# A change to a kernel

A Trainium2 kernel in Tile. Each change is traced through the code before it is run; then its result is given, and at the end why.

## The reference

~~~python
import jax, jax.numpy as jnp
from jax import lax
import numpy as np
D_MODEL = 2048
BATCH = 1
SEQ = 256
DEPTH = 2
N_MEM = 256
NUM_MIXERS = 2
N_A = (DEPTH + 1) // 2
N_B = DEPTH // 2
MIX_WIDTH = (3 * D_MODEL) // 4
XA_HEADS = 4
XA_WIDTH = D_MODEL - MIX_WIDTH
XA_DIM = XA_WIDTH // XA_HEADS
HGRN_HEAD_DIM = 128
HGRN_HEADS = MIX_WIDTH // HGRN_HEAD_DIM
GLA_HEADS = 4
GLA_KEY_WIDTH = MIX_WIDTH // 2
GLA_DK = GLA_KEY_WIDTH // GLA_HEADS
GLA_DV = MIX_WIDTH // GLA_HEADS
GLA_GATE_RANK = 16
GLA_GATE_NORMALIZER = 16.0
CHUNK = 64
D_FF = ((8 * D_MODEL // 3 + 255) // 256) * 256
EPS = 1e-6
HGRN_IN = 4 * MIX_WIDTH + XA_WIDTH
GLA_IN = 2 * GLA_KEY_WIDTH + 2 * MIX_WIDTH + GLA_GATE_RANK + XA_WIDTH
kernel_name = "hgrn2_gla_interleaved_memxattn_trunk"
def _rmsnorm(x, gain):
    xf = x.astype(jnp.float32)
    y = xf * lax.rsqrt(jnp.mean(xf * xf, axis=-1, keepdims=True) + EPS)
    return (y * gain.astype(jnp.float32)).astype(x.dtype)
def _split_heads(t, n_heads):
    return t.reshape(t.shape[:-1] + (n_heads, t.shape[-1] // n_heads))
def _chunk_gated_linear_attention(q, k, v, log_a):
    b, t, h, dk = q.shape
    dv = v.shape[-1]
    n = t // CHUNK
    def to_chunks(u):
        return u.reshape(b, n, CHUNK, h, u.shape[-1]).transpose(1, 0, 3, 2, 4)
    mask = jnp.tril(jnp.ones((CHUNK, CHUNK), dtype=bool))
    def step(state, inp):
        qc, kc, vc, gc = inp
        cum = jnp.cumsum(gc, axis=2)
        inter = jnp.einsum('bhtd,bhde->bhte', qc * jnp.exp(cum), state)
        diff = cum[:, :, :, None, :] - cum[:, :, None, :, :]
        decay = jnp.exp(jnp.where(mask[:, :, None], diff, -jnp.inf))
        scores = jnp.einsum('bhtd,bhsd,bhtsd->bhts', qc, kc, decay)
        intra = jnp.einsum('bhts,bhse->bhte', scores, vc)
        last = cum[:, :, -1, :]
        new_state = jnp.exp(last)[..., None] * state + jnp.einsum(
            'bhsd,bhse->bhde', kc * jnp.exp(last[:, :, None, :] - cum), vc)
        return new_state, inter + intra
    s0 = jnp.zeros((b, h, dk, dv), jnp.float32)
    _, out = lax.scan(step, s0, (to_chunks(q), to_chunks(k), to_chunks(v), to_chunks(log_a)))
    return out.transpose(1, 0, 3, 2, 4).reshape(b, t, h, dv)
def _gated_head_norm(o, gain, gate_raw, n_heads):
    of = o * lax.rsqrt(jnp.mean(o * o, axis=-1, keepdims=True) + EPS) * gain.astype(jnp.float32)
    gate = jax.nn.silu(_split_heads(gate_raw.astype(jnp.float32), n_heads))
    y = of * gate
    return y.reshape(y.shape[:2] + (n_heads * y.shape[-1],))
def _hgrn2_mixer(hn, w_in, lb, onorm):
    f32 = jnp.float32
    proj = hn @ w_in
    q, f, i, g, xq = jnp.split(proj, [MIX_WIDTH, 2 * MIX_WIDTH, 3 * MIX_WIDTH, 4 * MIX_WIDTH], axis=-1)
    f = lb + (1.0 - lb) * jax.nn.sigmoid(f.astype(f32))
    log_f = jnp.log(f)
    k = 1.0 - f
    q = jax.nn.silu(q.astype(f32))
    o = _chunk_gated_linear_attention(
        _split_heads(q, HGRN_HEADS), _split_heads(k, HGRN_HEADS),
        _split_heads(i.astype(f32), HGRN_HEADS), _split_heads(log_f, HGRN_HEADS))
    y = _gated_head_norm(o, onorm, g, HGRN_HEADS)
    return y.astype(hn.dtype), xq
def _gla_mixer(hn, w_in, w_gk, b_gk, onorm):
    f32 = jnp.float32
    proj = hn @ w_in
    kw, w, r = GLA_KEY_WIDTH, MIX_WIDTH, GLA_GATE_RANK
    q, k, v, g, gk_low, xq = jnp.split(
        proj, [kw, 2 * kw, 2 * kw + w, 2 * kw + 2 * w, 2 * kw + 2 * w + r], axis=-1)
    log_a = jax.nn.log_sigmoid((gk_low @ w_gk + b_gk).astype(f32)) / GLA_GATE_NORMALIZER
    q = q.astype(f32) * (GLA_DK ** -0.5)
    o = _chunk_gated_linear_attention(
        _split_heads(q, GLA_HEADS), _split_heads(k.astype(f32), GLA_HEADS),
        _split_heads(v.astype(f32), GLA_HEADS), _split_heads(log_a, GLA_HEADS))
    y = _gated_head_norm(o, onorm, g, GLA_HEADS)
    return y.astype(hn.dtype), xq
def _memory_attention(xq, mem_n, w_kv):
    f32 = jnp.float32
    k, v = jnp.split(mem_n @ w_kv, 2, axis=-1)
    q = _split_heads(xq, XA_HEADS).astype(f32)
    k = _split_heads(k, XA_HEADS).astype(f32)
    v = _split_heads(v, XA_HEADS).astype(f32)
    s = jnp.einsum('bthd,bmhd->bhtm', q, k) * (XA_DIM ** -0.5)
    p = jax.nn.softmax(s, axis=-1)
    o = jnp.einsum('bhtm,bmhd->bthd', p, v)
    return o.reshape(o.shape[:2] + (XA_WIDTH,)).astype(xq.dtype)
def setup_inputs(seed: int = 0) -> dict:
    key = jax.random.key(seed)
    ks = jax.random.split(key, 20)
    f32 = jnp.float32
    def nrm(k, shape, scale):
        return jax.random.normal(k, shape, f32) * scale
    def gain(k, shape):
        return 1.0 + 0.02 * jax.random.normal(k, shape, f32)
    return {
        "x": jax.random.normal(ks[0], (BATCH, SEQ, D_MODEL), f32),
        "mem": jax.random.normal(ks[1], (BATCH, N_MEM, D_MODEL), f32),
        "norm_mix": gain(ks[2], (DEPTH, D_MODEL)),
        "norm_ffn": gain(ks[3], (DEPTH, D_MODEL)),
        "norm_mem": gain(ks[4], (D_MODEL,)),
        "norm_final": gain(ks[5], (D_MODEL,)),
        "hgrn_w_in": nrm(ks[6], (N_A, D_MODEL, HGRN_IN), D_MODEL ** -0.5),
        "hgrn_lb_logits": nrm(ks[7], (N_A, MIX_WIDTH), 0.5),
        "hgrn_onorm": gain(ks[8], (N_A, HGRN_HEAD_DIM)),
        "gla_w_in": nrm(ks[9], (N_B, D_MODEL, GLA_IN), D_MODEL ** -0.5),
        "gla_w_gk": nrm(ks[10], (N_B, GLA_GATE_RANK, GLA_KEY_WIDTH), GLA_GATE_RANK ** -0.5),
        "gla_b_gk": nrm(ks[11], (N_B, GLA_KEY_WIDTH), 0.01),
        "gla_onorm": gain(ks[12], (N_B, GLA_DV)),
        "w_mem_kv": nrm(ks[13], (DEPTH, D_MODEL, 2 * XA_WIDTH), D_MODEL ** -0.5),
        "w_out": nrm(ks[14], (DEPTH, D_MODEL, D_MODEL), D_MODEL ** -0.5),
        "w_gate_up": nrm(ks[15], (DEPTH, D_MODEL, 2 * D_FF), D_MODEL ** -0.5),
        "w_down": nrm(ks[16], (DEPTH, D_FF, D_MODEL), D_FF ** -0.5),
    }
def reference(x, mem, norm_mix, norm_ffn, norm_mem, norm_final,
              hgrn_w_in, hgrn_lb_logits, hgrn_onorm,
              gla_w_in, gla_w_gk, gla_b_gk, gla_onorm,
              w_mem_kv, w_out, w_gate_up, w_down):
    mem_n = _rmsnorm(mem, norm_mem)
    cs = jnp.cumsum(jax.nn.softmax(hgrn_lb_logits.astype(jnp.float32), axis=0), axis=0)
    lbs = cs - cs[0:1]
    h = x
    for layer in range(DEPTH):
        hn = _rmsnorm(h, norm_mix[layer])
        j = layer // NUM_MIXERS
        if layer % NUM_MIXERS == 0:
            y, xq = _hgrn2_mixer(hn, hgrn_w_in[j], lbs[j], hgrn_onorm[j])
        else:
            y, xq = _gla_mixer(hn, gla_w_in[j], gla_w_gk[j], gla_b_gk[j], gla_onorm[j])
        xa = _memory_attention(xq, mem_n, w_mem_kv[layer])
        h = h + jnp.concatenate([y, xa], axis=-1) @ w_out[layer]
        hn = _rmsnorm(h, norm_ffn[layer])
        gate, up = jnp.split(hn @ w_gate_up[layer], 2, axis=-1)
        h = h + (jax.nn.silu(gate) * up) @ w_down[layer]
    return _rmsnorm(h, norm_final)
_drawn_inputs = setup_inputs
def setup_inputs(seed=0):
    import zlib
    import numpy as np
    out = dict(_drawn_inputs(seed))
    spreads = {}
    factors = {'norm_ffn': 2.727,
     'norm_mem': 8.0,
     'norm_final': 7.528,
     'hgrn_onorm': 4.132,
     'gla_b_gk': 25.355,
     'gla_onorm': 40.937}
    for name, (base, spread) in spreads.items():
        noise = np.random.default_rng([zlib.crc32(name.encode()), seed]).standard_normal(out[name].shape)
        drawn = base * np.exp(spread * noise) if base else spread * noise
        out[name] = __import__('jax').numpy.asarray(drawn.astype(out[name].dtype))
    for name, factor in factors.items():
        out[name] = (out[name] * factor).astype(out[name].dtype)
    return out
~~~

## The kernel

This version passes the check below. Parts that the changes do not touch are left out, as marked.

~~~python
from contextlib import ExitStack
import numpy as np
import concourse.bass as bass
import concourse.tile as tile
from concourse import mybir
from concourse._compat import with_exitstack
F32 = mybir.dt.float32
F32R = mybir.dt.float32r
BF16 = mybir.dt.bfloat16
U8 = mybir.dt.uint8
AF = mybir.ActivationFunctionType
ALU = mybir.AluOpType
AX = mybir.AxisListType
P = 128
T = 256
NT = T // P
D = 2048
KT = D // P
NQ = KT // 4
MIX = 1536
XA = 512
XH = 4
DFF = 5632
GR = 16
DK = 192
DV = 384
EPS = 1e-6
LEVELS = (1, 2, 4, 8, 16, 32, 64)
@with_exitstack
def trunk_kernel(ctx: ExitStack, tc: tile.TileContext, x, mem, norm_mix, norm_ffn, norm_mem,
                 norm_final, hgrn_w_in, hgrn_lb_logits, hgrn_onorm, gla_w_in, gla_w_gk,
                 gla_b_gk, gla_onorm, w_mem_kv, w_out, w_gate_up, w_down, c_ident, c_mask, out):
    nc = tc.nc
    const = ctx.enter_context(tc.tile_pool(name="const", bufs=1))
    wts = ctx.enter_context(tc.tile_pool(name="wts", bufs=1))
    away = ctx.enter_context(tc.tile_pool(name="away", bufs=1, space=bass.MemoryType.DRAM))
    opp = ctx.enter_context(tc.tile_pool(name="opp", bufs=8))
    work = ctx.enter_context(tc.tile_pool(name="work", bufs=1))
    small = ctx.enter_context(tc.tile_pool(name="small", bufs=4))
    psum = ctx.enter_context(tc.tile_pool(name="psum", bufs=8, space=bass.MemoryType.PSUM))
    def bank(name):
        return psum.tile([P, 512], F32, tag="bank", name=name)
    mm_ps = aux_ps = bank
    ident = const.tile([P, P], F32, name="ident")
    nc.scalar.dma_start(out=ident, in_=c_ident)
    mem_v = mem[0].rearrange("(t p) d -> p t d", p=P)
# ... lines 47 to 55 stand in the diff
    prow = work.tile([P, P], F32, tag="scx", name="prow")
    nc.gpsimd.memset(prow, 0.0)
    h = const.tile([P, NT, D], F32, name="h")
    mask = const.tile([P, len(LEVELS) + 1, 64], U8, name="mask")
    mhalf = const.tile([P, 32], F32, name="mhalf")
# ... lines 61 to 66 stand in the diff
    g_mix = [pv[:, 0:16], pv[:, 16:32]]
    g_ffn = [pv[:, 32:48], pv[:, 48:64]]
    g_mem = gm
    g_ho = pv[:, 76:77]
    b_gk = [pv[:, 77:81], pv[:, 81:85]]
    g_go = pv[:, 85:88]
    lbt = const.tile([P, 4, 12], F32, name="lbt")
    lb = lbt[:, 2, :]
    oml = lbt[:, 3, :]
    def load_x(i):
        x_v = x[0].rearrange("(t p) d -> p t d", p=P)
        nc.sync.dma_start(out=h[:, :, i * 512:(i + 1) * 512], in_=x_v[:, :, i * 512:(i + 1) * 512])
    def load_params():
        rows = (
            (0, norm_mix.rearrange("l (k p) -> (l k) p", p=P)),
            (32, norm_ffn.rearrange("l (k p) -> (l k) p", p=P)),
            (64, hgrn_lb_logits[0].rearrange("(k p) -> k p", p=P)),
            (76, hgrn_onorm),
            (85, gla_onorm[0].rearrange("(k p) -> k p", p=P)),
        )
        for r0, src in rows:
            nc.sync.dma_start(out=prow[r0:r0 + src.shape[0], :], in_=src)
        bgk = gla_b_gk[0].rearrange("(h c) -> h c", c=DK)
        nc.sync.dma_start(out=prow[77:81, :], in_=bgk[:, 0:P])
        nc.sync.dma_start(out=prow[81:85, 0:DK - P], in_=bgk[:, P:DK])
        maskf = work.tile([P, len(LEVELS) + 1, 64], F32, tag="Q", name="maskf")
        nc.sync.dma_start(out=maskf, in_=c_mask)
        pp = aux_ps("pp")
        nc.tensor.transpose(out=pp[:, 0:P], in_=prow, identity=ident)
        nc.vector.tensor_copy(pv, pp[:, 0:P])
        nc.gpsimd.tensor_copy(mask, maskf)
        lg = pv[:, 64:76]
        nc.vector.tensor_tensor(out=lbt[:, 0, :], in0=lg, in1=lg, op=ALU.subtract)
        nc.scalar.activation(out=lbt[:, 1, :], in_=lbt[:, 0, :], func=AF.Exp)
        nc.vector.reciprocal(out=lbt[:, 2, :], in_=lbt[:, 1, :])
        nc.vector.tensor_tensor(out=lbt[:, 1, :], in0=lbt[:, 1, :], in1=lbt[:, 2, :], op=ALU.mult)
        nc.vector.tensor_tensor(out=lb, in0=lbt[:, 1, :], in1=lbt[:, 1, :], op=ALU.subtract)
        nc.vector.tensor_scalar(out=oml, in0=lb, scalar1=-1.0, scalar2=1.0, op0=ALU.mult, op1=ALU.add)
    class Engine:
        kept = False
        def __init__(self, engine):
            self.engine = engine
            self.last = self.hold = None
        def __getattr__(self, name):
            func = getattr(self.engine, name)
            def issue(*args, **kwargs):
                ins = func(*args, **kwargs)
                if Engine.kept:
                    tc.keep_in_program_order(ins)
                elif self.hold:
                    tc.add_manual_dep(ins.ins, self.hold, mybir.DependencyInfo(
                        mybir.DependencyClass.NoSync, mybir.DependencyReason.DATA), reason="held")
                self.hold, self.last = None, ins.ins.name
                return ins
            return issue
    pe, ve, ac = Engine(nc.tensor), Engine(nc.vector), Engine(nc.scalar)
    def here():
        return [(e, e.last) for e in (ve, ac)]
    def held(behind, func, *args):
        for e, last in behind:
            e.hold = last
        return func(*args)
    waiting = []
    def due(key, work):
        waiting.append((key, len(waiting), work))
        waiting.sort(key=lambda w: w[0])
    def mark(key):
        while waiting and waiting[0][0] <= key:
            waiting.pop(0)[2]()
    def rstd(ss, n, dim, name):
        v = small.tile([P, 8], F32, tag="rv", name=f"{name}_v")
        r = small.tile([P, 8], F32, tag="rr", name=f"{name}_r")
        ve.tensor_scalar(out=v[:, 0:n], in0=ss, scalar1=1.0 / dim, scalar2=EPS, op0=ALU.mult, op1=ALU.add)
        nc.gpsimd.tensor_tensor(out=r[:, 0:n], in0=v[:, 0:n], in1=mhalf[:, 0:n], op=ALU.pow)
        return r
    def square_sum(src, acc, name):
        junk = work.tile([P, 512], BF16, tag="junk", name=f"junk_{name}")
        ac.activation(out=junk[:, 0:src.shape[1]], in_=src, func=AF.Square, accum_out=acc)
    class Quad:
# ... lines 146 to 150 left out
        def put(self, k, n, ps, gain=None):
            ho = self.h[:, k:k + n, :].rearrange("p k t -> p (k t)")
            lo = self.l[:, k:k + n, :].rearrange("p k t -> p (k t)")
            if gain is None:
                ac.activation(out=ho, in_=ps, func=AF.Copy)
                ve.tensor_tensor(out=lo, in0=ps, in1=ho.bitcast(F32), op=ALU.subtract)
            else:
                ac.activation(out=ho, in_=ps, func=AF.Copy, scale=gain)
# ... lines 159 to 178 left out
    def later(*pieces):
        pending.extend(pieces)
# ... lines 181 to 191 left out
    def new_raw():
        i = n_w[0]
        n_w[0] += 1
        return i, wts.tile([P, 4, 512], F32, tag="raw", name=f"raw{i}", bufs=3)
    def split(src, name, by=2):
# ... lines 197 to 201 left out
        for k in range(0, n, by):
            j = min(k + by, n)
            ac.copy(out=both[:, 0, k:j, 0:m], in_=src[:, k:j, :])
# ... lines 205 to 207 left out
    def weights(w, k0, nk, c0, n):
        i, raw = new_raw()
        m = 1 if i == 0 else nk
        for j in range(0, nk, m):
            nc.sync.dma_start(out=raw[:, j:j + m, 0:n],
                              in_=w[(k0 + j) * P:(k0 + j + m) * P, c0:c0 + n].rearrange("(k p) c -> p k c", p=P))
        return [p for k in range(0, nk, 2) for p in split(raw[:, k:k + 2, 0:n], f"{i}_{k}", 1 if i == 0 else 2)]
    def project(quads, order, w, c0, n, name, parts=None, prep=None, by_tile=None, onto=None, key=None):
# ... lines 216 to 218 left out
            groups = [([qi], range(NT)) for qi in range(len(order))]
        else:
            groups = [(range(len(order)), [t]) for t in range(NT)]
        got = {}
        for qis, ts in groups:
            for qi in qis:
                q = order[qi]
                if prep:
                    prep(q)
                if qi not in got:
                    got[qi] = weights(w, 4 * q, 4, c0, n)
                    if key is not None:
                        mark(key + qi)
                    if onto and qi == 0:
                        for t in range(NT):
                            ac.copy(out=ps[0][t], in_=onto(t))
                for k, (hi, lo) in enumerate(got[qi]):
                    if key is None and (k == 2 or (k == 0 and qi > 0)):
                        step()
                    first = qi == 0 and k == 0 and not onto
                    last = qi == len(order) - 1 and k == 3
                    for t in ts:
                        xh, xl = quads[q].x(k, t)
                        for i, (o, m) in enumerate(parts):
                            acc = ps[i][t][:, 0:m]
                            free = dict(skip_group_check=True) if onto else {}
                            pe.matmul(acc, xh, hi[:, o:o + m], start=first, stop=False, **free)
                            pe.matmul(acc, xh, lo[:, o:o + m], start=False, stop=False, **free)
                            pe.matmul(acc, xl, hi[:, o:o + m], start=False, stop=last, **free)
            if by_tile is not None:
                by_tile(ts[0], ps[0][ts[0]])
        return ps if len(parts) > 1 else ps[0]
    PAIRS = "SSOSSOSB"
    HOMES = (("hq", "hq"),) * 4 + (("F", "K"), ("T", "sc"), ("Q", None), ("v", "gate"))
    FACTORS = {"S": ("x10", "x00", "x01", "x11", "s", "d0", "u", "z"), "O": ("x10", "x00", "x01", "x11", "d0", "d1"),
               "B": ("x10", "x00", "x01", "x11", "s", "d0", "u", "z", "d1")}
    class Forms:
        def __init__(self, p, name):
            self.kind = PAIRS[p]
            self.names = FACTORS[self.kind]
            n = len(self.names)
            th, tl = HOMES[p]
            if tl is None:
                both = work.tile([P, 2, n, P], F32R, tag=th, name=f"{name}hl")
                self.h, self.l = both[:, 0], both[:, 1]
            else:
                pool = opp if th == "hq" else work
                self.h = pool.tile([P, n, P], F32R, tag=th, name=f"{name}h")
                self.l = pool.tile([P, n, P], F32R, tag=tl, name=f"{name}l")
            self.name = name
        def get(self, name):
            i = self.names.index(name)
            return self.h[:, i, :], self.l[:, i, :]
        def put(self, ps, gains):
            g = work.tile([P, 8, P], F32, tag="stg", name=f"{self.name}g", bufs=2)
            for k in range(2):
                ac.activation(out=g[:, 2 * k:2 * k + 2, :], in_=ps[:, 2 * k * P:(2 * k + 2) * P].rearrange(
                    "p (a t) -> p a t", t=P), func=AF.Copy, scale=gains[k])
            tt = ve.tensor_tensor
            def parts(i, j, n):
                ac.copy(out=self.h[:, i:i + n, :], in_=g[:, j:j + n, :])
                tt(out=self.l[:, i:i + n, :], in0=g[:, j:j + n, :], in1=self.h[:, i:i + n, :].bitcast(F32), op=ALU.subtract)
            if self.kind == "O":
                tt(out=g[:, 4:6, :], in0=g[:, 1:3, :], in1=g[:, 0:4:3, :], op=ALU.subtract)
                parts(0, 0, 6)
                return
            ve.scalar_tensor_tensor(out=g[:, 4, :], in0=g[:, 0, :], scalar=-1.0, in1=g[:, 3, :],
                                           op0=ALU.mult, op1=ALU.subtract)
            tt(out=g[:, 5, :], in0=g[:, 1, :], in1=g[:, 0, :], op=ALU.subtract)
            tt(out=g[:, 6, :], in0=g[:, 3, :], in1=g[:, 5, :], op=ALU.subtract)
            tt(out=g[:, 7, :], in0=g[:, 2, :], in1=g[:, 6, :], op=ALU.subtract)
            parts(0, 0, 8)
            if self.kind == "B":
                tt(out=g[:, 4, :], in0=g[:, 2, :], in1=g[:, 3, :], op=ALU.subtract)
                parts(8, 4, 1)
    TIMES = {"S": (1,) * 7, "O": (0, 2, 2, 2, 2, 0, 0), "H": (0, 2, 2, 2, 1, 0, 1)}
    def load_pair(raw, w, p, c0, c1, n):
# ... lines 296 to 301 stand in the diff
                              in_=w[2 * p * P:(2 * p + 2) * P, c:c + n].rearrange("(k p) c -> p k c", p=P))
    def seven(i, raw, between=None):
        n = raw.shape[2]
        tt = ve.tensor_tensor
        b00, = split(raw[:, 0:1, :], f"{i}a")
        b11, b10 = split(raw[:, 2:4, :], f"{i}b")
        if between:
            between()
        tt(out=raw[:, 0:2, :], in0=raw[:, 0:4:2, :], in1=raw[:, 1:2, :].broadcast_to([P, 2, n]), op=ALU.subtract)
        tt(out=raw[:, 2, :], in0=raw[:, 2, :], in1=raw[:, 0, :], op=ALU.add)
        tt(out=raw[:, 3, :], in0=raw[:, 3, :], in1=raw[:, 2, :], op=ALU.subtract)
        t5, t7 = split(raw[:, 0:2, :], f"{i}c")
        t6, t4 = split(raw[:, 2:4, :], f"{i}d")
        return {1: ("x00", b00), 2: ("x01", b10), 3: ("z", b11), 4: ("x11", t4), 5: ("s", t5), 6: ("u", t6), 7: ("d0", t7)}
    def further(g):
        tt = ve.tensor_tensor
        ve.scalar_tensor_tensor(out=g[:, 4, :], in0=g[:, 1, :], scalar=-1.0, in1=g[:, 3, :], op0=ALU.mult, op1=ALU.subtract)
        tt(out=g[:, 5, :], in0=g[:, 0, :], in1=g[:, 1, :], op=ALU.subtract)
        tt(out=g[:, 6, :], in0=g[:, 3, :], in1=g[:, 5, :], op=ALU.subtract)
        tt(out=g[:, 7, :], in0=g[:, 2, :], in1=g[:, 6, :], op=ALU.subtract)
    class Pair:
        MORE = ("s", "d0", "u", "z")
        def __init__(self, name, more):
            self.main = opp.tile([P, 2, 4, P], F32R, tag="hq", name=f"{name}x")
            self.more = opp.tile([P, 2, 4, P], F32R, tag="tq", name=f"{name}m") if more else None
            self.name = name
        def x(self, k, t):
            return self.main[:, 0, 2 * k + t, :], self.main[:, 1, 2 * k + t, :]
        def get(self, name):
            if name in self.MORE:
                i = self.MORE.index(name)
                return self.more[:, 0, i, :], self.more[:, 1, i, :]
            return self.x(int(name[2]), int(name[1]))
        def put(self, ps, gains):
            v = ps.rearrange("p (a t) -> p a t", t=P)
            if self.more is None:
                for k in range(2):
                    a = slice(2 * k, 2 * k + 2)
                    ac.activation(out=self.main[:, 0, a, :], in_=v[:, a, :], func=AF.Copy, scale=gains[k])
                    ve.scalar_tensor_tensor(out=self.main[:, 1, a, :], in0=v[:, a, :], scalar=gains[k],
                                                   in1=self.main[:, 0, a, :].bitcast(F32), op0=ALU.mult, op1=ALU.subtract)
                return
            g = work.tile([P, 8, P], F32, tag="stg", name=f"{self.name}g", bufs=2)
            for k in range(2):
                a = slice(2 * k, 2 * k + 2)
                ac.activation(out=g[:, a, :], in_=v[:, a, :], func=AF.Copy, scale=gains[k])
            further(g)
            for part, j in ((self.main, 0), (self.more, 4)):
                ac.copy(out=part[:, 0], in_=g[:, j:j + 4, :])
                ve.tensor_tensor(out=part[:, 1], in0=g[:, j:j + 4, :], in1=part[:, 0].bitcast(F32), op=ALU.subtract)
    class Pairs:
        def __init__(self, a, b):
            self.pairs = a, b
        def x(self, k, t):
            return self.pairs[k // 2].x(k % 2, t)
    class More:
        def __init__(self, quad, j, tag, name):
            self.x = lambda k, t: quad.x(2 * j + k, t)
            a = slice(2 * j, 2 * j + 2)
            g = work.tile([P, 8, P], F32, tag="stg", name=f"{name}g", bufs=2)
            ve.tensor_tensor(out=g[:, 0:4, :], in0=quad.h[:, a, :].bitcast(F32).rearrange("p k (t c) -> p (k t) c", c=P),
                             in1=quad.l[:, a, :].bitcast(F32).rearrange("p k (t c) -> p (k t) c", c=P), op=ALU.add)
            further(g)
            self.more = (opp if tag == "hq" else work).tile([P, 2, 4, P], F32R, tag=tag, name=f"{name}m")
            ac.copy(out=self.more[:, 0], in_=g[:, 4:8, :])
            ve.tensor_tensor(out=self.more[:, 1], in0=g[:, 4:8, :], in1=self.more[:, 0].bitcast(F32), op=ALU.subtract)
        def get(self, name):
            if name in Pair.MORE:
                i = Pair.MORE.index(name)
                return self.more[:, 0, i, :], self.more[:, 1, i, :]
            return self.x(int(name[2]), int(name[1]))
    class Half:
        def __init__(self, quads, p):
            self.x = lambda k, t: quads[p // 2].x(p % 2 * 2 + k, t)
    def project_two(pairs, plan, w, c0, c1, n, name, give, view=lambda ps: ps, onto=None, prep=None, behind=None,
                    base=0):
        ps, out = {}, []
        if any(c.isdigit() for c in plan):
            order, plan = [base + int(c) for c in plan[::2]], plan[1::2]
        else:
            sevens, plains = iter(range(len(PAIRS))), iter(range(plan.count("S"), len(PAIRS)))
            order = [next(sevens if c == "S" else plains) for c in plan]
        left = {b: plan.count("S") * (b < 8) + 2 * plan.count("-") * (b in (2, 3, 4, 8)) for b in range(1, 9)}
        def product(b, left_factor, right):
            first = b not in ps
            if first:
                ps[b] = bank(f"{name}p{b}")
            left[b] -= 1
            (xh, xl), (hi, lo) = left_factor, right
            acc = ps[b][:, 0:n]
            pe.matmul(acc, xh, hi, start=first, stop=False)
            pe.matmul(acc, xh, lo, start=False, stop=False)
            pe.matmul(acc, xl, hi, start=False, stop=left[b] == 0)
        def add(to, b, other):
            ve.tensor_tensor(out=to, in0=view(ps[b][:, 0:n]), in1=other, op=ALU.add)
        def early():
            l, r = give()
            out.extend((l(0), l(1), r(0), r(1)))
            s0, s1, e1, e0 = out
            ac.copy(out=s0, in_=view(ps[1][:, 0:n]))
            add(e1, 6, s0)
            add(s1, 7, e1)
            add(e0, 5, s1)
            add(e1, 5, e1)
            if onto:
                for to, part in zip(onto, out):
                    ve.tensor_tensor(out=to, in0=to, in1=part, op=ALU.add)
                out[:] = onto
        for at, (p, kind) in enumerate(zip(order, plan)):
            if prep:
                prep(at)
            i, raw = new_raw()
            if kind == "S":
                load_pair(raw, w, p, c0, c1, n)
                todo = held(behind, seven, i, raw[:, :, 0:n]) if behind else seven(i, raw[:, :, 0:n])
                last = at == plan.rindex("S")
                for b in (1, 6, 7, 5, 2, 4, 3) if last else (3, 2, 1, 5, 7, 6, 4):
                    product(b, pairs[p].get(todo[b][0]), todo[b][1])
                if last and at == len(plan) - 1:
                    early()
                elif len(pending) > MANY:
                    step()
                continue
            load_pair(raw, w, p, c0, c1, n)
            b00, b01 = split(raw[:, 0:2, 0:n], f"{i}a", 2 if i else 1)
            b11, b10 = split(raw[:, 2:4, 0:n], f"{i}b")
            if at > 0 and at == plan.rindex("S") + 1:
                early()
            for k, (lf, rt) in enumerate(((b00, b01), (b10, b11))):
                step()
                for b, t, right_factor in ((2, 0, lf), (4, 1, lf), (8, 1, rt), (3, 0, rt)):
                    if b == 8 and len(pending) > MANY:
                        step()
                    product(b, pairs[p].x(k, t), right_factor)
        for to, b in zip(out, (2, 4, 3, 8)):
            add(to, b, to)
    def project_halves(forms, kinds, w, c0, c1, name, key, keep):
        left = {b: sum(TIMES[kind][b - 1] for kind in kinds) for b in range(1, 8)}
        ps = {}
        def product(b, left_factor, right):
            first = b not in ps
            if first:
                ps[b] = bank(f"{name}p{b}")
            left[b] -= 1
            (xh, xl), (hi, lo) = left_factor, right
            pe.matmul(ps[b], xh, hi, start=first, stop=False)
            pe.matmul(ps[b], xh, lo, start=False, stop=False)
            pe.matmul(ps[b], xl, hi, start=False, stop=left[b] == 0)
        for p, kind in enumerate(kinds):
            Engine.kept = keep <= p
            i, raw = new_raw()
            load_pair(raw, w, p, c0, c1, 512)
            x = forms[p].get
            last = p == len(PAIRS) - 1
            if kind == "S":
                todo = seven(i, raw, lambda: mark(key + p))
                for b in (1, 2, 6, 7, 5, 4, 3) if last else (1, 3, 2, 5, 7, 6, 4):
                    product(b, x(todo[b][0]), todo[b][1])
            else:
                b00, b01 = split(raw[:, 0:2, :], f"{i}a")
                mark(key + p)
                b11, b10 = split(raw[:, 2:4, :], f"{i}b")
                todo = [[(2, "x00", b00), (5, "x10", b01), (4, "x10", b00), (3, "d0", b01)]]
                if kind == "O":
                    todo.append([(2, "x01", b10), (5, "x11", b11), (4, "x11", b10), (3, "d1", b11)])
                else:
                    ve.tensor_tensor(out=raw[:, 3, :], in0=raw[:, 3, :], in1=raw[:, 2, :], op=ALU.subtract)
                    e1, = split(raw[:, 3:4, :], f"{i}c")
                    todo.append([(2, "x01", b10), (3, "x01", b11), (7, "x11", b11), (4, "x11", e1)])
                todo = [m for ms in zip(*todo) for m in ms] if last else todo[0] + todo[1]
                for b, f, right in todo:
                    product(b, x(f), right)
            step()
        return ps
    SEVEN = 3
    MANY = 12
    def h_quad(hq, q, gain, ss, name, queue=later, sevens=SEVEN):
        for t in range(NT):
            square_sum(h[:, t, q * 512:(q + 1) * 512], ss[:, t, q:q + 1], f"{name}{q}{t}")
        def turn():
            both = []
            for p in (2 * q, 2 * q + 1):
                both.append(Pair(f"{name}{p}", p < sevens))
                ps = transposes([lambda t, c=(2 * p + k) * P: h[:, t, c:c + P] for k in range(2)], f"tp_{name}{p}")
                both[-1].put(ps, [gain[:, 2 * p + k:2 * p + k + 1] for k in range(2)])
            hq[q] = Pairs(*both)
            hq.setdefault("pairs", {}).update({2 * q: both[0], 2 * q + 1: both[1]})
        queue(turn)
    def h_forms(forms, n, gain, ss, name):
        for t in range(NT):
            square_sum(h[:, t, n * 512:(n + 1) * 512], ss[:, t, n:n + 1], f"{name}{n}{t}")
        def turn(p):
            forms[p] = Forms(p, f"{name}{p}")
            ps = aux_ps(f"tp_{name}{p}")
            turns(ps, [h[:, t, (2 * p + k) * P:(2 * p + k + 1) * P] for t, k in ((1, 0), (0, 0), (0, 1), (1, 1))])
            forms[p].put(ps, [gain[:, 2 * p + k:2 * p + k + 1] for k in range(2)])
        later(lambda: turn(2 * n), lambda: turn(2 * n + 1))
    def h_scale(ss, name):
        red = small.tile([P, NT], F32, tag="hred", name=f"{name}_red")
        ve.reduce_sum(out=red, in_=ss, axis=AX.X)
        return rstd(red, NT, D, name)
    def new_ss(name):
        return small.tile([P, NT, NQ], F32, tag="hss", name=name)
    def add_h(ps, c0, n):
        for t in range(NT):
            hs = h[:, t, c0:c0 + n]
            ve.tensor_tensor(out=hs, in0=ps[t][:, 0:n], in1=hs, op=ALU.add)
    MEM = ("0-1-2-4-3-6-5S7-", "0-1-2-4-3S5S6-7-")
    def more_of(quads, p, tag, name, behind=None):
        pairs = quads["pairs"]
        pairs[p] = held(behind, More, quads[p // 2], p % 2, tag, name) if behind else More(quads[p // 2], p % 2, tag, name)
    def quad_pairs(quads):
        quads["pairs"] = {p: Half(quads, p) for p in range(len(PAIRS))}
# ... lines 515 to 520 stand in the diff
        if q not in seen:
            if q > 0:
                load_mem(q)
            memq[q] = make_quad(Quad("tq", f"mem{q}"), lambda k, t: mtok[q][:, t, k * P:(k + 1) * P],
                                lambda k: g_mem[:, 4 * q + k:4 * q + k + 1])
            for p in (2 * q, 2 * q + 1):
                if f"{p}S" in MEM[0]:
# ... lines 528 to 537 stand in the diff
        return rstd(mred, NT, D, "rm")
    kT, vm = [], []
    for l in range(2):
        kv = side([P, 2, XH * T], f"kv{l}")
        kT.append(kv[:, 0, :].rearrange("p (h t) -> p h t", t=T))
        vm.append(kv[:, 1, :].rearrange("p (m c) -> p m c", c=XA))
        ks = work.tile([P, NT, XA], F32, tag="stg", name=f"ks{l}", bufs=2)
        project_two(memq["pairs"], MEM[l], w_mem_kv[l], 0, XA, XA, f"m{l}",
                    lambda: [lambda t: ks[:, t, :], lambda t: vm[l][:, t, :]], prep=prep_mem if l == 0 else None)
        if l == 0:
            later(*[lambda p=p: more_of(memq, p, "hq", f"mem{p}") for p in range(len(PAIRS))
                    if f"{p}S" in MEM[1] and f"{p}S" not in MEM[0]])
            rm = mem_scale()
            load_params()
            hq, ss, first_turns = {}, new_ss("ss_x"), []
            for q in range(NQ):
                h_quad(hq, q, g_mix[0], ss, "hx", later if q > 1 else first_turns.append)
        for d in (ks, vm[l]):
            for t in range(NT):
                ac.activation(out=d[:, t, :], in_=d[:, t, :], func=AF.Copy, scale=rm[:, t:t + 1])
        def turn_keys(l=l, ks=ks):
            for j in range(2):
                tp = transposes([lambda t, c=2 * j + i: ks[:, t, c * P:(c + 1) * P] for i in range(2)], f"tk{l}{j}")
                ve.tensor_copy(kT[l][:, 2 * j:2 * j + 2, :].rearrange("p h t -> p (h t)"), tp)
        later(turn_keys)
    kv_out = away.tile([P, 2, XH * T], F32, name="kv_out")
    later(lambda: nc.scalar.dma_start(out=kv_out, in_=kv))
    def attention(l, ps, r, yq):
        xs = work.tile([P, NT, XA], F32, tag="stg", name=f"xs{l}", bufs=2)
        for t in range(NT):
            for c0, src in ps[t]:
                ac.activation(out=xs[:, t, c0:c0 + src.shape[1]], in_=src, func=AF.Copy, scale=r[:, t:t + 1])
        scale = float(P) ** -0.5
        st = {}
        def turn_queries():
            st["xT"] = xT = work.tile([P, XH, T], F32, tag="Q", name=f"xT{l}")
            for j in range(2):
                tp = transposes([lambda t, c=2 * j + i: xs[:, t, c * P:(c + 1) * P] for i in range(2)], f"tx{l}{j}")
                ve.tensor_copy(xT[:, 2 * j:2 * j + 2, :].rearrange("p h t -> p (h t)"), tp)
        def softmax(t):
            xT = st["xT"]
            prob = st["prob", t] = work.tile([P, XH, T], F32, tag="FK"[t], name=f"prob{l}{t}")
            mx, nb, sm, rs = [small.tile([P, XH], F32, tag=tg, name=f"{tg}{l}{t}") for tg in ("mx", "nb", "sm", "rs")]
            for j in range(2):
                sp = aux_ps(f"as{l}{t}{j}")
                for i in range(2):
                    pe.matmul(sp[:, i * T:(i + 1) * T], xT[:, 2 * j + i, t * P:(t + 1) * P],
                                     kT[l][:, 2 * j + i, :], start=True, stop=True)
                ve.tensor_reduce(out=mx[:, 2 * j:2 * j + 2], in_=sp.rearrange("p (h m) -> p h m", h=2),
                                        axis=AX.X, op=ALU.max)
                ve.tensor_scalar(out=nb[:, 2 * j:2 * j + 2], in0=mx[:, 2 * j:2 * j + 2],
                                        scalar1=-scale, scalar2=None, op0=ALU.mult)
                for i in range(2):
                    c = 2 * j + i
                    ac.activation(out=prob[:, c, :], in_=sp[:, i * T:(i + 1) * T], func=AF.Exp,
                                         scale=scale, bias=nb[:, c:c + 1], accum_out=sm[:, c:c + 1])
            ve.reciprocal(out=rs, in_=sm)
            for c in range(XH):
                ve.tensor_scalar(out=prob[:, c, :], in0=prob[:, c, :],
                                        scalar1=rs[:, c:c + 1], scalar2=None, op0=ALU.mult)
        def turn_probs(m):
            pT = st["pT", m] = work.tile([P, XH, T], F32, tag=("T", "sc")[m], name=f"pT{l}{m}")
            for j in range(2):
                tp = transposes([lambda t, c=2 * j + i: st["prob", t][:, c, m * P:(m + 1) * P] for i in range(2)],
                                f"ap{l}{m}{j}")
                ve.tensor_copy(pT[:, 2 * j:2 * j + 2, :].rearrange("p h t -> p (h t)"), tp)
        def mix():
            quad = yq[3] = Quad("tq", f"y{l}_3")
            for j in range(2):
                op = aux_ps(f"ao{l}{j}")
                for i in range(2):
                    c = 2 * j + i
                    for m in range(2):
                        pe.matmul(op[:, i * T:(i + 1) * T], vm[l][:, m, c * P:(c + 1) * P],
                                         st["pT", m][:, c, :], start=m == 0, stop=m == 1)
                quad.put(2 * j, 2, op)
        later(turn_queries, None, lambda: softmax(0), lambda: softmax(1), None,
              lambda: turn_probs(0), lambda: turn_probs(1), mix)
    def decays(st, F, name):
# ... lines 617 to 619 left out
        at = 0
        for m in LEVELS[:-1]:
            tv = st["T"][m].rearrange("p (b o) -> p b o", o=2)
            nb = n * T // (2 * m)
            st["T"][2 * m] = tots[:, at:at + nb]
            ve.tensor_tensor(out=st["T"][2 * m], in0=tv[:, :, 0], in1=tv[:, :, 1], op=ALU.mult)
            at += nb
    def put_queries(st, Q, n0, n, ps, scale):
# ... lines 628 to 630 left out
        ac.activation(out=qv[:, :, :, 0], in_=v[:, :, :, 0], func=AF.Copy, scale=scale)
        for i in range(n):
            ac.activation(out=Q[:, 1, n0 + i, :].rearrange("p (b o m) -> p b o m", o=2, m=2)[:, :, 1, :],
# ... lines 634 to 636 left out
    def gated_scores(st, heads, name):
        nh = len(heads)
        ng = NT * nh
        def place(at, cols, i, ps, m):
            rows, n = ps.shape[0], at.shape[1]
            nb = 64 // m
            ve.copy_predicated(
                out=at[0:rows].rearrange("p g (b o m) -> p g b o m", o=2, m=m)[:, :, :, cols, :],
# ... lines 645 to 689 left out
        def across():
# ... lines 691 to 695 left out
            ac.copy(out=scx.rearrange("p a t -> p (a t)"), in_=px[:, 0:nh * P])
# ... lines 697 to 705 left out
    def hgrn_group(w, g, hq, r, yq):
        st = {}
        def stages(plan, *what):
            dst = []
            def give():
                for c0, name, func in what:
# ... lines 712 to 716 left out
            for d, (c0, name, func) in zip(dst, what):
                for t in range(NT):
                    ac.activation(out=d[:, t, :], in_=d[:, t, :], func=func, scale=r[:, t:t + 1])
# ... lines 720 to 763 left out
    def gla_pair(w, pr, dec, decay, hq, r, yq):
        kw = MIX // 2
        st = {}
        def turn_k():
            decays(st, dec[pr], f"g{pr}")
            K = st["K"] = work.tile([P, 4, T], F32, tag="K", name=f"GK{pr}")
            for j in range(2):
                tp = transposes([lambda t, i=i: ks[:, t, j, i * P:(i + 1) * P] for i in range(2)], f"tgk{pr}{j}")
                ac.copy(out=K[:, 2 * j:2 * j + 2, :].rearrange("p h t -> p (h t)"), in_=tp)
# ... lines 773 to 804 left out
        for d in dst:
            for t in range(NT):
                ac.activation(out=d[:, t, :, 0:DK], in_=d[:, t, :, 0:DK], func=AF.Copy, scale=r[:, t:t + 1])
# ... lines 808 to 813 left out
        for a in range(2):
# ... lines 815 to 820 left out
            for dst, func in ((gate[a], AF.Silu), (v[a], AF.Copy)):
                for t in range(NT):
                    ac.activation(out=dst[:, t, :], in_=dst[:, t, :], func=func, scale=r[:, t:t + 1])
            later(None, None, lambda a=a: read(a), None, lambda a=a: turn_y(a))
    def gla(hq, r, yq):
# ... lines 826 to 838 left out
        for t in range(NT):
            ac.activation(out=low[:, t, 0:GR], in_=psx[0][t][:, 0:GR], func=AF.Copy, scale=r[:, t:t + 1])
# ... lines 841 to 845 left out
        def decay(pr):
            F = dec[pr] = work.tile([P, 4, T], F32, tag="F", name=f"GF{pr}")
            ab = work.tile([P, 4, T], F32, tag="stg", name=f"ab{pr}", bufs=2)
            for a in range(2):
# ... lines 850 to 854 left out
                for j in range(2):
                    zs = zp[:, j * T:(j + 1) * T]
                    bz = b_gk[j][:, hd:hd + 1]
                    ac.activation(out=ab[:, 2 * a + j, :], in_=zs, func=AF.Abs, bias=bz)
# ... lines 859 to 862 left out
            ac.activation(out=abf, in_=abf, func=AF.Exp, scale=-1.0)
            ac.activation(out=abf, in_=abf, func=AF.Ln, bias=1.0)
            ve.tensor_tensor(out=Ff, in0=Ff, in1=abf, op=ALU.subtract)
            ac.activation(out=Ff, in_=Ff, func=AF.Exp, scale=1.0 / 16.0)
# ... lines 867 to 872 left out
    WHEN = (dict(sums=101, gate=101, turn=((102, 103), (104, 105)), back=(13, 101)),
            dict(sums=10, gate=12, turn=((12, 100), (12, 100)), back=(100, 101)),
            dict(sums=10, gate=12, turn=((12, 101), (12, 101)), back=(100, 101)),
            dict(sums=10, gate=11, turn=((13, 101), (13, 101)), back=(13, 101)))
    def ffn(l, forms, r, after, tail=None):
        sq = {}
        def up_block(b):
# ... lines 880 to 883 left out
            def sums():
# ... lines 885 to 887 left out
                ac.copy(out=e0, in_=ps[1])
# ... lines 889 to 891 left out
            def gate():
                e, s = got["e"], got["s"]
                for t in range(NT):
                    ac.activation(out=s[:, t, :], in_=s[:, t, :], func=AF.Silu, scale=r[:, t:t + 1])
# ... lines 896 to 908 left out
        def down(i, n, key, back):
# ... lines 910 to 920 left out
            def give_back():
                for t in range(NT):
                    ac.copy(out=hs[:, t, :], in_=ps[t])
# ... lines 924 to 937 left out
        for plan in ENDS[l]:
# ... lines 939 to 943 left out
            def give():
                parts.extend(work.tile([P, NT, 512], F32, tag="stg", name=f"fd{l}_{n + i}s", bufs=2) for i in range(2))
# ... lines 946 to 957 left out
    for l in range(2):
# ... lines 959 to 965 left out
        def y_done():
            flush()
            turned[:] = [here()]
# ... lines 969 to 975 left out
        def give():
            parts.extend(work.tile([P, NT, 512], F32, tag="stg", name=f"wo{l}_{n}s", bufs=2) for n in range(2))
# ... lines 978 to 990 left out
        else:
# ... lines 992 to 1004 left out
            def tail(t, ps):
# ... lines 1006 to 1011 left out
                for c0, c1 in ((0, 512), (1024, 1536), (512, 1024), (1536, D)):
                    hs = h[:, t, c0:c1]
                    if c0 == 1024:
                        ac.activation(out=hs, in_=hs, func=AF.Copy, scale=r[:, 0:1])
                    elif c1 < D:
# ... lines 1017 to 1020 left out
                    (nc.scalar if c0 >= 1024 else nc.sync).dma_start(out=out_v[:, t, c0:c1], in_=hs)
# ... lines 1022 to 1052 left out
~~~

## The check

Each version is built for the chip and then run in the instruction-level simulator with its race detector on. The run must end, and the outputs must be finite and agree with the reference within bounds. A version can fail by a data race, a semaphore race, a deadlock, NaN or inf, wrong values, a read of memory that it has not written, or a refusal by the build. The simulator fills memory that was never written with NaN and refuses most reads of bytes that still belong to an earlier tile. Tile gives a tile its slot at its first write; tiles of one tag take their slots in the order in which the code first writes them, while other ready work may be reordered; a deadlock over slots is found when the kernel is built.

## Change 1, to the kernel above

~~~diff
--- before.py
+++ after.py
@@ -47,9 +47,9 @@
     mtok = []
     for q, tg in enumerate(("F", "K", "Q", "sc")):
         mtok.append(work.tile([P, NT, 512], F32, tag=tg, name=f"mtok{q}"))
-    def load_mem(q):
-        nc.sync.dma_start(out=mtok[q], in_=mem_v[:, :, q * 512:(q + 1) * 512])
-    load_mem(0)
+    def load_mem(q, c0=0, c1=512):
+        nc.sync.dma_start(out=mtok[q][:, :, c0:c1], in_=mem_v[:, :, q * 512 + c0:q * 512 + c1])
+    load_mem(0, 0, 256)
     mrow = work.tile([P, P], F32, tag="T", name="mrow")
     nc.gpsimd.memset(mrow, 0.0)
     nc.sync.dma_start(out=mrow[0:KT, :], in_=norm_mem.rearrange("(k p) -> k p", p=P))
@@ -61,6 +61,8 @@
     nc.vector.memset(mhalf, -0.5)
     gm = const.tile([P, KT], F32, name="gm")
     pm = aux_ps("pm")
+    for i in range(8):
+        nc.tensor.matmul(pm[:, P:2 * P], prow, prow, start=True, stop=True)
     nc.tensor.transpose(out=pm[:, 0:P], in_=mrow, identity=ident)
     nc.vector.tensor_copy(gm, pm[:, 0:KT])
     pv = const.tile([P, P], F32, name="pv")
@@ -296,6 +298,8 @@
         if n_w[0] == 1:
             for k, j, c in ((0, 0, c0), (0, 1, c1), (1, 3, c0), (1, 2, c1)):
                 nc.sync.dma_start(out=raw[:, j, 0:n], in_=w[(2 * p + k) * P:(2 * p + k + 1) * P, c:c + n])
+                if k == 0 and c == c1:
+                    load_mem(0, 256, 512)
             return
         for j, c in ((slice(0, 4, 3), c0), (slice(1, 3), c1)):
             nc.sync.dma_start(out=raw[:, j, 0:n],
@@ -515,6 +519,8 @@
     memq = {}
     quad_pairs(memq)
     def prep_mem(at):
+        if at == 2:
+            begun.extend(here())
         seen = [int(c) // 2 for c in MEM[0][:2 * at:2]]
         p = int(MEM[0][2 * at])
         q = p // 2
@@ -528,10 +534,13 @@
                     later(None, lambda p=p: more_of(memq, p, "hq", f"mem{p}"))
         if at >= 4:
             load_x(at - 4)
+    begun = []
     def mem_scale():
         mss = small.tile([P, NT, 4], F32, tag="mss", name="mss", bufs=1)
         for q in range(NQ):
             for t in range(NT):
+                if q == 0:
+                    ac.hold = dict(begun)[ac]
                 square_sum(mtok[q][:, t, :], mss[:, t, q:q + 1], f"m{q}{t}")
         mred = small.tile([P, NT], F32, tag="mred", name="mred", bufs=1)
         ve.reduce_sum(out=mred, in_=mss, axis=AX.X)
~~~

### Trace

1. The hunks, in diff order.
 - `load_mem` gains column bounds. The start-up call writes only `mtok[0][:, :, 0:256]` (tag `F`).
 - Eight matmuls write `pm[:, 128:256]` from `prow` (tag `scx`), ahead of the `mrow` transpose into `pm[:, 0:128]`.
 - `load_pair`, in its `n_w[0] == 1` branch, issues `load_mem(0, 256, 512)` after the second of four weight DMAs.
 - `prep_mem` records `here()` in `begun` at `at == 2`.
 - `mem_scale` sets `ac.hold` for the two `q == 0` square sums.

2. The new DMA slices. For q=0, c0=0, c1=256, the destination is [128, 2, 256] and the source is `mem_v[:, :, 0:256]`, the same shape. For the second call both sides are columns 256 to 511. For q=1 to 3 the defaults give `q * 512 + 0` to `q * 512 + 512`, as before. Together the two calls cover the tile once, with no gap and no overlap. Shapes and bounds close.

3. The warm-up matmuls. Does anything write `prow` first? `nc.gpsimd.memset(prow, 0.0)` covers all of [128, 128] and precedes the matmuls in the code, so both operands are zeros. lhsT is [128, 128], rhs is [128, 128], and the output is 128 fp32 columns at bytes 512 to 1023 of one bank. The contraction and output shapes match.

4. Can those matmuls disturb `gm`? Each has `start=True, stop=True`, so each clears the bank's written bits and then overwrites. The Trainium skill's PSUM page says that such a start clears bits and not data. The transpose comes after all eight and writes columns 0 to 127. `nc.vector.tensor_copy(gm, pm[:, 0:KT])` reads columns 0 to 15 only. The zeros in columns 128 to 255 have no reader among the printed lines. A later write to `prow` in `load_params` is ordered after these reads by the tile dependencies. This closes.

5. The hold. `begun = []` is bound after the `def` of `prep_mem` but before `project_two` runs it, so the closure resolves. `here()` yields `(ve, last)` and `(ac, last)`. `Engine` defines no equality, so instances hash by identity and `dict(begun)[ac]` finds the entry.

6. Is `begun` filled when `mem_scale` reads it? `MEM[0]` is "0-1-2-4-3-6-5S7-": eight trips, `at` 0 to 7. The trip `at == 2` happens once inside `project_two(..., prep=prep_mem if l == 0 else None)`, and `mem_scale()` runs after that call returns. By trip 2, `ac` has issued `split` copies, so the name is real. The edge goes from a later ScalarE activation to an earlier ScalarE instruction, so it points backward and adds no cycle. `issue` clears `hold` afterwards. This closes.

7. The split load, first trip of `project_two` with l=0. The order of the code is:
 - `if prep: prep(at)` calls `prep_mem(0)`;
 - `i, raw = new_raw()` moves `n_w[0]` from 0 to 1;
 - `load_pair(raw, w, p, c0, c1, n)` enters the `n_w[0] == 1` branch.
 Inside it the tuples are (0,0,c0), (0,1,c1), (1,3,c0), (1,2,c1). The condition `k == 0 and c == c1` holds on the second only, since c0=0 and c1=512. So the second half is loaded exactly once, but only after `prep_mem(0)` has returned.

8. What does `prep_mem(0)` read? `MEM[0][:0:2]` is empty, so `seen = []`; p=0, q=0. The branch `if q not in seen` is taken and `if q > 0` is not. Next comes `memq[q] = make_quad(Quad("tq", f"mem{q}"), lambda k, t: mtok[q][:, t, k * P:(k + 1) * P], ...)`. For k=0 and k=1 the source columns are 0 to 127 and 128 to 255, which are loaded. For k=2 and k=3 they are 256 to 383 and 384 to 511, which no instruction has written at this point.

9. Could the k=2 and k=3 reads be queued until after `load_pair`? The body of `make_quad` is left out, so its own timing cannot be quoted. The printed call passes the source and gain functions and stores the returned quad, with no `later` around it. Its neighbour in the same block, `later(None, lambda p=p: more_of(...))`, spells out deferral at the call where it is wanted. At least the first half must be issued before trip 0's first product: trip 0 uses `pairs[p].x(k, t)` through `Half`, which reads `quads[0].x(0..1, t)`. If the second half were queued, `step()` in trip 0 could issue it after the load. No printed line shows such queuing.

10. With the immediate reading, the instruction stream is as follows. The DMA to columns 0:256 comes first. Then come the transposes of `mtok[0]` blocks 0 to 3 for both t, then the weight DMAs, with the DMA to columns 256:512 among them. Dependencies follow program order. Blocks 2 and 3 have no earlier writer to wait for, and the later DMA becomes a write after those reads and waits for them. The wait therefore holds the data back until the wrong bytes have been read. Reordering cannot repair this.

11. Are those bytes filled by some older tile? `mtok[0]` has tag `F` in `work` with `bufs=1`, and nothing printed before it uses `F`. Its per-partition row is 2 × 512 × 4 = 4096 bytes. For each t, bytes 1024 to 2047 of the 2048-byte row are unwritten, so the transposes read NaN fill. They would feed pair 1 at `at == 1`, hence K and V of layer 0, and the same quad serves the second memory projection.

12. The square sums. They read all of `mtok[0]` after the loop, when both DMAs precede them in the code. q=1 to 3 are loaded whole by `load_mem(q)` inside `prep_mem`, just before their `make_quad`. Only quad 0 lost that order. The middle trip `at == 3` (p=4, q=2) loads 512 columns and then reads 512, so it is sound.

13. Weighing. The warm-up matmuls, the slice arithmetic and the hold all close. The fault found is that columns 256 to 511 of `mtok[0]` are read by the transposes for quad 0 before the DMA that writes them is issued. It does not depend on the schedule once `make_quad` issues its reads at the call. The remaining doubt is its unprinted body. The forecast is a read of never-written memory, met before any NaN could reach the output.

Verdict before the run: it reads memory that it has not written, or goes out of bounds (chance of passing: 30 in 100).

### Result

The version produced NaN or inf.

~~~text
NonfiniteError: tp_mem0h_1071_118 has 32768 nan elements, 100%
~~~

## Trying a fix

Step 10 found this fault. `tp_mem0h` is likely quad `mem0`'s transpose, and 32768 is 128 × 256: one block of unwritten `mtok[0]` over both t. The repair must put trip 0's `prep` after `load_pair`, which keeps the split and the DMA order.

~~~diff
--- before.py
+++ after.py
@@ -413,5 +413,5 @@
                 out[:] = onto
         for at, (p, kind) in enumerate(zip(order, plan)):
-            if prep:
+            if prep and n_w[0] > 0:
                 prep(at)
             i, raw = new_raw()
@@ -428,4 +428,6 @@
                 continue
             load_pair(raw, w, p, c0, c1, n)
+            if prep and i == 0:
+                prep(at)
             b00, b01 = split(raw[:, 0:2, 0:n], f"{i}a", 2 if i else 1)
             b11, b10 = split(raw[:, 2:4, 0:n], f"{i}b")
~~~

In trip 0 both halves of `mtok[0]` now have their DMAs in the code before `make_quad` reads them, and `memq[0]` still exists before the first product. Only `new_raw` and the DMAs move ahead of `prep`; the order of compute instructions stays. Later trips are untouched, since `n_w[0]` is above 0. The risk is a second fault behind the NaN, such as a slot wait in the unprinted lines, which looks small. Chance of passing: 88 in 100.

The patched version passed the check.

The run confirms that trip 0's `prep` after `load_pair` ends the NaN, and no second fault showed; the patched version was not run on a chip. The patch cures the fault and gives up no part of the change. "The repair must put" is too strong: `load_mem(0, 256, 512)` before `make_quad` in `prep_mem` would also do, at the cost of the DMA order. That `n_w[0]` starts at 0 rests on a left-out line.

## Why change 1 failed

The deciding rule comes from the language's dependency tracking: a reader depends only on writes emitted before it, and a later write waits for that reader. The NaN fill comes from the check's description. Before change 1, `load_mem(0)` loaded all 512 columns ahead of every reader.

By the code's order a chip would be harmed too: nothing makes the transposes wait for the second DMA, so they would read whatever SBUF held (not run).

The trace in hindsight. The cause was right, but the predicted form was not. Steps 7, 8 and 10 decided it.

Step 13 is false in giving "a read of never-written memory" as the form of the failure: the simulator let the read through and stopped at a NaN result. Step 11 had already said "the transposes read NaN fill", which is the reported form.

Step 9 rested on the left-out `make_quad`. The failing run, and the pass once trip 0's load came first, bear out its immediate reading.

To carry over. When a load is split and its second part is moved into a helper that another step calls later, find the first reader of that part in emission order: here the prep callback ran before the helper. A dependency tracker cannot make a read wait for a write emitted after it.
